# A change to a kernel

A Trainium2 kernel in raw Bass. Each change is traced through the code before it is run; then its result is given, and at the end why.

## The inputs

From the reference program:

~~~python
D_MODEL = 2048
BATCH = 1
SEQ = 256
DEPTH = 2
EPS = 1e-6
M_WIDTH = D_MODEL // 4
M_HEAD_DIM = 128
M_HEADS = M_WIDTH // M_HEAD_DIM
M_CHUNK = 128
M_CONV = 4
S_WIDTH = D_MODEL // 4
S_GROUP = 16
S_GROUPS = S_WIDTH // S_GROUP
S_STATE = 64
S_DT_MIN = 0.001
S_DT_MAX = 0.1
N_WIDTH = D_MODEL - M_WIDTH - S_WIDTH
N_HEAD_DIM = 128
N_HEADS = N_WIDTH // N_HEAD_DIM
N_KV_HEADS = N_HEADS // 4
CMP_BLOCK = 32
CMP_STRIDE = 16
CMP_HIDDEN = N_HEAD_DIM
SLC_BLOCK = 64
SLC_TOPK = 16
WINDOW = 512
Q_BLOCK = 128
ROPE_THETA = 10000.0
NEG_INF = -1e30
FORCED_SCORE = 1e9
D_FF = ((8 * D_MODEL // 3 + 127) // 128) * 128
FFN_CONV = 3
PROJ_SIZES = (2 * M_WIDTH, M_WIDTH, M_WIDTH, M_HEADS, M_HEADS, S_WIDTH, N_WIDTH, 6 * N_KV_HEADS * N_HEAD_DIM, 3 * N_HEADS)
D_PROJ = 4 * M_WIDTH + 2 * M_HEADS + S_WIDTH + N_WIDTH + 6 * N_KV_HEADS * N_HEAD_DIM + 3 * N_HEADS
kernel_name = "hybrid_mlstm_s5_nsa_trunk"
~~~

The reference program's inputs, by name, type and shape:

~~~text
x: float32 [1, 256, 2048]
c: float32 [1, 2048]
positions: int32 [1, 256]
w_ada: float32 [2, 2048, 12288]
b_ada: float32 [2, 12288]
g_pre_mix: float32 [2, 2048]
g_post_mix: float32 [2, 2048]
g_pre_ffn: float32 [2, 2048]
g_post_ffn: float32 [2, 2048]
w_in: float32 [2, 2048, 5152]
w_out: float32 [2, 2048, 2048]
m_conv_w: float32 [2, 4, 1024]
m_conv_b: float32 [2, 1024]
m_i_bias: float32 [2, 4]
m_f_bias: float32 [2, 4]
m_norm_g: float32 [2, 4, 128]
s_lam_re: float32 [2, 32, 64]
s_lam_im: float32 [2, 32, 64]
s_log_dt: float32 [2, 32]
s_b_re: float32 [2, 32, 64, 16]
s_b_im: float32 [2, 32, 64, 16]
s_c_re: float32 [2, 32, 16, 64]
s_c_im: float32 [2, 32, 16, 64]
s_d: float32 [2, 512]
s_w_glu: float32 [2, 512, 512]
s_b_glu: float32 [2, 512]
n_cmp_pos: float32 [2, 2, 32, 128]
n_cmp_w1: float32 [2, 2, 4096, 128]
n_cmp_w2: float32 [2, 2, 128, 128]
f_w_up: float32 [2, 2048, 11008]
f_conv_w: float32 [2, 3, 5504]
f_conv_b: float32 [2, 5504]
f_w_down: float32 [2, 5504, 2048]
~~~

## The kernel

This version passes the check below. Parts that the changes do not touch are left out, as marked.

~~~python
import numpy as np
import concourse.bass as bass
from concourse import mybir
from concourse.alu_op_type import AluOpType as ALU
from contextlib import ExitStack
F32 = mybir.dt.float32
F32R = mybir.dt.float32r
I32 = mybir.dt.int32
BF16 = mybir.dt.bfloat16
ACT = mybir.ActivationFunctionType
AX = mybir.AxisListType
P = 128
D, SEQ, DEPTH = 2048, 256, 2
EPS = 1e-6
KT = D // P
# ... lines 16 to 22 left out
SC = 2 * S_GROUP
SL = 4
# ... lines 25 to 30 left out
CW = 32
CG = P // CW
DFF = ((8 * D // 3 + 127) // 128) * 128
FT = DFF // P
# ... lines 35 to 43 left out
CH = KT * P // 2
# ... lines 45 to 64 left out
C_UP = C_OUT + 2 * KT
C_DOWN = C_UP + 4 * FT
# ... lines 67 to 80 left out
T_O, T_U, T_Q, T_KV, T_QK, T_V = 0, 4, 8, 16, 28, 36
NPROJ = 40
T_KC, T_VC, T_KS, T_VS, T_KW, T_VW = (T_KV + 2 * j for j in range(6))
W_S5 = NPROJ
# ... lines 85 to 92 left out
CMP_TILE, IN_TILE, OUT_TILE, GLU_TILE, MB_TILE = 10, 18, 22, 32, 35
# ... lines 94 to 124 left out
AW = 1024
AU = 6 * D // AW
# ... lines 127 to 142 left out
for _name, _w in (("g_pre_mix", KT), ("g_post_mix", KT), ("g_pre_ffn", KT), ("g_post_ffn", KT), ("m_conv_w", 32),
# ... lines 144 to 152 left out
for _name, _w in (("ident", P), ("ones", P), ("inv_freq", 1), ("half_pi", 1), ("quarter", 1), ("eps", 1), ("magic", 1),
                  ("rot", P), ("mask", 2 * P), ("mask_t", P), ("cmp_mask", TT * NC), ("cmp_valid", TT * NC),
# ... lines 155 to 159 left out
def trunk(nc, x, c_cols, pos, consts, aux_d, ada_d, ada_b, glu_d, stream, out):
    with ExitStack() as ctx:
        def sb(name, shape, dt=F32):
            return ctx.enter_context(nc.sbuf_tensor(name, shape, dt))
        xs = sb("xs", [P, TT, D])
        at_xs = nc.sbuf_base - TT * D * 4
        side = nc.alloc_sbuf_tensor_at("side", [P, TT * D], F32, offset=at_xs, align_bytes=32)
        scratch = sb("scratch", [P, 2 * KT * SEQ])
        at = nc.sbuf_base - 2 * KT * SEQ * 4
        hT = nc.alloc_sbuf_tensor_at("hT", [P, KT, 2, SEQ], F32R, offset=at, align_bytes=32)
        hT_hi, hT_lo = hT[:, :, 0, :], hT[:, :, 1, :]
        mix = sb("mix", [P, NMIX, SEQ])
        mix_lo = nc.alloc_sbuf_tensor_at("mix_lo", [P, KT, SEQ], F32R, offset=nc.sbuf_base - NMIX * SEQ * 4, align_bytes=32)
        ring = sb("ring", [P, RING, CH])
        w_hi = sb("w_hi", [P, SPLIT, CH], F32R)
        at_hi = nc.sbuf_base - SPLIT * CH * 4
        ada_hi = nc.alloc_sbuf_tensor_at("ada_hi", [P, SPLIT * CH], F32, offset=at_hi, align_bytes=32)
        w_lo = sb("w_lo", [P, SPLIT, CH], F32R)
        at_lo = nc.sbuf_base - SPLIT * CH * 4
        ada_lo = nc.alloc_sbuf_tensor_at("ada_lo", [P, SPLIT * CH], F32, offset=at_lo, align_bytes=32)
        x_hi = sb("x_hi", [P, 2, SEQ], F32R)
        cmp_s = nc.alloc_sbuf_tensor_at("cmp_s", [P, 2 * SEQ], F32, offset=nc.sbuf_base - 2 * SEQ * 4, align_bytes=32)
        ff_a = nc.alloc_sbuf_tensor_at("ff_a", [P, 2, SEQ], F32, offset=nc.sbuf_base - 2 * SEQ * 4, align_bytes=32)
# ... lines 183 to 188 stand in the diff
        aux = sb("aux", [P, A_W])
        cst = sb("cst", [P, K_W])
        rope_c = sb("rope_c", [P, SEQ])
        rope_s = sb("rope_s", [P, SEQ])
        mod = sb("mod", [P, 3, KT])
        mod2 = sb("mod2", [P, 3, KT])
        modA = sb("modA", [P, KT])
        gg = sb("gg", [P, KT])
        ada_b_c = sb("ada_b_c", [P, DEPTH * AU * UG])
        fold = sb("fold", [P, CW])
        unit_b = sb("unit_b", [P, P], BF16)
        causal_b = sb("causal_b", [P, P], BF16)
# ... lines 201 to 212 left out
        gt_d = nc.dram_tensor("gate_rows", (DEPTH, 2, D), F32).ap()
# ... lines 214 to 217 left out
        ps = ctx.enter_context(nc.psum_tensor("ps", [P, 8, 512], F32))
# ... lines 219 to 221 left out
        def K(name, a=None, b=None, p=P):
            o, w = K_OFF[name]
            return cst[0:p, o + (a or 0):o + (w if b is None else b)]
        ident, ones = K("ident"), K("ones")
        class Signal:
            def __init__(self, name, per_layer=None):
                self.sem = ctx.enter_context(nc.semaphore(name))
                self.per_layer = per_layer
                self.given = 0
            def by(self, ins, n=1):
                self.given += n
                ins.then_inc(self.sem, n)
                return ins
            def wait(self, eng, l, k):
                eng.wait_ge(self.sem, l * self.per_layer + k)
            def chain(self, eng, l, ins):
                self.by(ins)
                eng.wait_ge(self.sem, self.given)
        def sem(name):
            return ctx.enter_context(nc.semaphore(name))
        cst_in, cst_rest, x_in, c_in, pos_in = sem("cst_in"), sem("cst_rest"), sem("x_in"), sem("c_in"), sem("pos_in")
        aux_in = sem("aux_in")
        ring_full = [sem(f"ring_full{s}") for s in range(RING)]
        ada_full = [sem(f"ada_full{s}") for s in range(ASLOT)]
        out_done = [sem(f"out_done{t}") for t in range(TT)]
        w_used = sem("w_used")
        x_kept, x_back = sem("x_kept"), sem("x_back")
        x_root = sem("x_root")
        gain_in = sem("gain_in")
        hi_ready = sem("hi_ready")
        raw_free = sem("raw_free")
        head_used = sem("head_used")
        head_w_full = [sem(f"head_w_full{s}") for s in range(HS)]
        cmp_full = sem("cmp_full")
        xt_ready, sh_ready = sem("xt_ready"), sem("sh_ready")
        xhi_ready, xlo_ready = sem("xhi_ready"), sem("xlo_ready")
        head_full = [sem(f"head_full{s}") for s in range(HEAD_SLOTS)]
        b_in, bias_tr, bias_ready = sem("b_in"), sem("bias_tr"), sem("bias_ready")
        ada_step, ada_sum = sem("ada_step"), sem("ada_sum")
        mod_ready = sem("mod_ready")
# ... lines 262 to 268 stand in the diff
        dve = Signal("dve")
        act = Signal("act")
        x_ready = Signal("x_ready", 4)
        xn_ready = sem("xn_ready")
        h_tr = Signal("h_tr", 16)
        modA_ready = Signal("modA_ready", 2)
        h_hi = Signal("h_hi", 2 * KT)
        h_tmp = Signal("h_tmp", 2 * (8 - len(H_BY_ACT)))
        h_lo = Signal("h_lo", 16)
        y_done, y_sq = Signal("y_done", 2 * sum(Y_PARTS) - 2), Signal("y_sq", 2 * sum(Y_PARTS))
        half_sq = Signal("half_sq", 2)
# ... lines 280 to 285 stand in the diff
        gate_ev = Signal("gate_ev", 2)
        s5_pd, s5_pa = Signal("s5_pd", 3), Signal("s5_pa", 4)
        s5_turn, s5_tab = Signal("s5_turn", 2), Signal("s5_tab", 2)
        s5_u = Signal("s5_u", 1)
        s5_pow = Signal("s5_pow", UT)
        s5_bt, s5_bt_ev, s5_dd = Signal("s5_bt", 1), Signal("s5_bt_ev", 1), Signal("s5_dd", 1)
        s5_pb = Signal("s5_pb", UT)
        s5_tr, s5_tr_ev = Signal("s5_tr", UT), Signal("s5_tr_ev", UT)
        s5_own, s5_own_ev = Signal("s5_own", UT), Signal("s5_own_ev", UT)
        s5_zero = Signal("s5_zero", 1)
        st_in, st_out, st_own = sem("st_in"), sem("st_out"), sem("st_own")
# ... lines 297 to 319 left out
        ff_tap, ff_conv, ff_gelu, ff_mul = sem("ff_tap"), sem("ff_conv"), sem("ff_gelu"), sem("ff_mul")
        ff_side, ff_sum = sem("ff_side"), sem("ff_sum")
        every = [v for v in list(locals().values()) if isinstance(v, Signal)]
        S5T = mix[:, W_S5:W_S5 + 16, :]
        s5_u2, s5_cos, s5_sin, s5_dec = (
            S5T[:, 4 * i:4 * i + 4, :].rearrange("p a b -> p (a b)").rearrange("p (j n) -> p j n", j=ST) for i in range(4))
        gt_row = mix[:, W_S5 + 4:W_S5 + 12, :].rearrange("p a b -> p (a b)")
# ... lines 327 to 341 left out
        xT = mix[:, W_S5:W_S5 + KT, :]
# ... lines 343 to 345 left out
        def x_out(j):
            k = j % KT - X_TWICE
            if k >= 0:
                return hT[:, KT - X_KEPT // 2 + k // 2, k % 2, :], mix_lo[:, K_OUT[j % KT], :]
            return x_hi[:, j % 2, :], x_lo[:, j % 2, :]
        def y_count(n, t, q):
            return n * TT * Y_PARTS[0] + t * Y_PARTS[n] + q + 1
        def y_wait(eng, l, n, t, q):
            if t == TT - 1 and q == Y_PARTS[n] - 1:
# ... lines 355 to 360 stand in the diff
            return (TT * XN_PARTS + (TT * XN_PARTS - XN_FAR) * joint_count(l, n)) if l or n else 0
        def held(t):
            return mix[:, t:t + 4, :].rearrange("p a b -> p (a b)")
        def head_w(c):
            s = c % HS
            return ring[:, s, :] if s < RING else held((3 * KT // 2, KT // 2, 3 * KT // 4)[s - RING])
        def raw(l, n):
            if l == 0 and n < CMP_HELD:
                return held((W_S5 + 4, W_S5 + 8, W_S5 + 12, KT // 2, 3 * KT // 4)[n])
# ... lines 370 to 374 left out
        def mod_col(u):
            u = u % AU
            m, at = (mod2, (u - 4) * UG) if 4 <= u < 10 else (mod, (u + 2) % AU * UG)
# ... lines 378 to 384 left out
        blk_all = side[:, 0:2 * CB * CW].rearrange("p (v s w) -> p v s w", v=2, s=CB)
# ... lines 386 to 398 left out
        m_dt = [pair(W_S5), hflat[:, 512:1024]]
        m_swb = [pair(W_S5 + 2), hflat[:, 1536:2048]]
# ... lines 401 to 419 left out
        def _(sp):
# ... lines 421 to 423 left out
            def load(l, at, src):
# ... lines 425 to 438 left out
                to = ring[:, s, :]
                if at in RING_RAW[l][R_GLU:]:
                    to = to.rearrange("p (k n) -> p k n", k=4)
                sp.dma_start(to, src).then_inc(ring_full[s], 16)
# ... lines 443 to 508 left out
        def _(pool):
            def wait(sem_, value):
                value = value if isinstance(value, int) else pool.to_reg(value)
                pool.wait_ge(c_in, 16)
                pool.wait_ge(sem_, value)
            def unit(u):
                if not isinstance(u, int):
                    u = nc.s_assert_within(u, 0, DEPTH * AU - 1)
# ... lines 517 to 569 left out
        def _(pe):
# ... lines 571 to 577 left out
            def norm_transposes(l, n):
                for t in range(TT):
                    for b in range(8):
# ... lines 581 to 586 left out
                        for k in range(2):
                            m = pe.transpose(ps[:, b, k * SEQ + t * P:k * SEQ + (t + 1) * P],
                                             xn[:, t, (2 * b + k) * P:(2 * b + k + 1) * P], ident)
                        if t == TT - 1:
                            h_tr.by(m)
            def busy_until_scaled(l, n):
                x_half.wait(pe, l, 2 * n + 1)
                for i in range(9):
                    pe.matmul(ps[:, 0, 0:SEQ], ident, cst[:, 0:SEQ], start=True, stop=True)
# ... lines 596 to 668 left out
            for b in range(4):
                m = pe.matmul(ps[:, b, :], K("ones", p=1), c_row[:, b * 512:(b + 1) * 512], start=True, stop=True)
            m.then_inc(c_spread, 1)
            pe.wait_ge(b_in, 32)
            pe.transpose(ps[:, 4, 0:P], b_row[:, 0:P], ident)
            pe.transpose(ps[:, 4, P:P + 64], b_row[0:64, P:2 * P], K("ident", 0, 64, 64)).then_inc(bias_tr, 1)
# ... lines 675 to 677 left out
            def head_products(k):
                h_hi.wait(pe, 0, k + 1)
                for j in range(HT):
                    c = HG * (k // 2) + j // HW
                    if k % 2 == 0 and j % HW == 0:
                        pe.wait_ge(head_w_full[c % HS], c // HS * 16 + 16)
                    bank, off = head_tile(0, j)
                    o = j % HW * 2 * P + k % 2 * P
                    m = pe.matmul(ps[:, bank, off:off + SEQ], head_w(c)[:, o:o + P], h_f[:, k % HF, :],
                                  start=k == 0 and j % 2 == 0, stop=k == KT - 1 and j % 2 == 1)
                    if k == KT - 1:
                        m.then_inc(w_used, 2)
                    elif k % 2 and j % HW == HW - 1:
# ... lines 691 to 696 stand in the diff
                def s5_b_transposes():
                    pe.wait_ge(cst_rest, 16)
                    pe.wait_ge(aux_in, l * 16 + 16)
                    for part, name in ((0, "s_b_re"), (1, "s_b_im")):
                        for ut in range(UT):
                            m = pe.transpose(ps[:, s5_bank + part, ut * P:(ut + 1) * P], A(name, ut * P, (ut + 1) * P), ident)
                    s5_bt.by(m)
                def s5_in_weights(ut):
                    s5_pb.wait(pe, l, ut + 1)
# ... lines 706 to 712 left out
                    for part in range(2):
                        for q in range(SQ):
                            m = pe.transpose(ps[:, s5_bank + part, q * P:(q + 1) * P],
                                             pw_b[:, part, q, :, :].rearrange("p k c -> p (k c)"), ident)
                    s5_tr.by(m)
                def s5_own_weights(ut):
# ... lines 719 to 726 left out
                    for q in range(SQ):
# ... lines 728 to 733 left out
                        m = pe.matmul(ps[0:SC, own_bank, q * P:q * P + SC], ident[:, qs], s5_skip(ut)[:, qs],
# ... lines 735 to 765 left out
                def compress(i):
# ... lines 767 to 772 left out
                    for j in range(8):
                        pos_i = 8 * qr + j
                        g = pos_i % CG * CW
                        m = pe.matmul(ps[g:g + CW, 5, 0:P], blk_all[:, v, pos_i, :], raw(l, R_CMP + i)[:, j * P:(j + 1) * P],
# ... lines 777 to 790 left out
                def v_tokens(a):
# ... lines 792 to 794 left out
                    for h in range(2):
                        for s in range(2):
                            m = pe.transpose(ps[:, 4, (2 * h + s) * P:(2 * h + s + 1) * P],
                                             mix[:, (T_VS, T_VW)[a] + h, s * P:(s + 1) * P], ident)
                    vt_mm.by(m)
                def m_tokens(ck):
# ... lines 801 to 805 left out
                    for h in range(MH):
                        m = pe.transpose(ps[:, 7, h * P:(h + 1) * P], mix[:, T_V + h, ck * P:(ck + 1) * P], ident)
# ... lines 808 to 821 left out
                def select(bank, r, ck):
# ... lines 823 to 825 left out
                    for h in range(MH):
                        m_last[0] = pe.matmul(ps[:, bank, h * P:(h + 1) * P], K("sel", h * P, (h + 1) * P, 4),
# ... lines 828 to 832 left out
                        m_last[0] = pe.matmul(ps[:, bank, h * P:(h + 1) * P], mix[:, T_QK + 4 + h, ck * P:(ck + 1) * P],
                                              mix[:, T_QK + h, ck * P:(ck + 1) * P], start=True, stop=True)
                def gate_columns():
                    in_ev.wait(pe, l, N_G + 1)
                    for t in range(TT):
                        m = pe.transpose(ps[:, 7, 32 * t:32 * t + 24], sg24[:, t * P:(t + 1) * P], K("ident", 0, 24, 24))
                    sg_mm.by(m)
                def scores(n):
                    g, qt, kind = ITEMS[n]
# ... lines 842 to 848 stand in the diff
                    for h in range(GQ):
                        q = mix[:, T_Q + GQ * g + h, qt * P:(qt + 1) * P]
                        if kind == 0:
                            m = pe.matmul(ps[:, 2, h * 16:h * 16 + NC], q, kcT[:, g * NC:(g + 1) * NC],
                                          start=True, stop=True)
                        else:
                            kt = (T_KS if kind == 1 else T_KW) + g
                            nk = (qt + 1) * P
                            pe.matmul(ps[:, 2 + h // 2, (h % 2) * SEQ:(h % 2) * SEQ + nk], q, mix[:, kt, 0:nk],
                                      start=h % 2 == 0, stop=False)
                            if h % 2:
                                m = pe.matmul(ps[:, 2 + h // 2, :].rearrange("p (c s) -> p c s", c=2)[:, :, qt * P:(qt + 1) * P],
                                              unit_b[:, :], causal_b[:, :].unsqueeze(1).to_broadcast([P, 2, P]),
                                              start=False, stop=True)
                    ns_s.by(m)
                def weights_t(n):
# ... lines 865 to 872 left out
                    for s in range(1 if kind == 0 else qt + 1):
                        for h in range(GQ):
                            if kind == 0:
                                m = pe.transpose(ps[0:NC, 4, h * P:(h + 1) * P], pr[:, n % 2, h, 0:NC], ident)
                            else:
                                m = pe.transpose(ps[:, 4 + s, h * P:(h + 1) * P], pr[:, n % 2, h, s * P:(s + 1) * P], ident)
# ... lines 879 to 902 left out
                for n in range(0 if l else HT, NT):
# ... lines 904 to 936 left out
                        if n == OUT_AT[i]:
                            s5_out(*divmod(i, 3))
                    if n == ITEM_TILE - 2:
                        v_tokens(0)
                    if n == ITEM_TILE:
                        v_tokens(1)
                    if 0 <= n - ITEM_TILE < NI:
                        scores(n - ITEM_TILE)
                    if 0 <= n - ITEM_TILE - 1 < NI:
# ... lines 946 to 951 stand in the diff
                        glu_z.wait(pe, l, 4)
                        mg_d.wait(pe, l, 2)
                        for ck in range(2):
                            pe.transpose(ps[:, 7, 4 * ck:4 * ck + 4], rows(3, ck * P, (ck + 1) * P), K("ident", 0, 4, 4))
                        m_row.wait(pe, l, 1)
                        for ck in range(2):
                            m = pe.transpose(ps[:, 7, 8 + 4 * ck:12 + 4 * ck], rows(0, ck * P, (ck + 1) * P), K("ident", 0, 4, 4))
                        mb_mm.by(m)
                    if n == NT - 2:
                        select(2, 6, 0)
                    if n == NT - 1:
                        mc_a.wait(pe, l, 2)
                        ns_e.wait(pe, l, NI)
# ... lines 965 to 1018 left out
                def m_back(ck, bank):
                    m_h.wait(pe, l, ck + 1)
                    for h in range(MH):
                        m = pe.transpose(ps[:, bank, h * P:(h + 1) * P], m_hb[:, h * P:(h + 1) * P], ident)
                    m_tr.by(m)
                vt_ev.wait(pe, l, 4)
                for h in range(MH):
                    m = pe.transpose(ps[:, 7, h * P:(h + 1) * P], mix[:, T_QK + 4 + h, 0:P], ident)
# ... lines 1027 to 1094 left out
                        m.then_inc(w_used, 1)
                def up(i, k):
                    for col in range(2):
                        c = S_UP + 4 * k + 2 * col
                        wide_proj(l * NS + i * BODY + c, c, (2 * k + col) % FREE,
                                  l * (FREE + 2 * FT) + i * 10 + (2 * k + col + 1))
                first_up()
                for k in range(1, 5):
                    up(0, k)
# ... lines 1104 to 1110 stand in the diff
                    to_tokens(l * NS + i * BODY + c, l * NXS + i * 10 + (X_OUT + k), c, k if peeled else k + 2,
                              (l + 1) * (FREE + 2 * FT) if peeled and k == 0 else None)
                for k in range(10):
                    down(0, k, peeled=True)
                with pe.Fori(1, 4) as i:
                    for k in range(10):
                        down(i, k)
                down(4, 0)
                last_to_tokens(l, (l + 1) * NS - 4, (l + 1) * NXS - 2, NS - 4, FT - 2)
        @block.scalar
        def _(s):
# ... lines 1122 to 1130 left out
            s.activation(ada_b_c[:, :], ps[:, 4, 0:DEPTH * AU * UG], ACT.Copy).then_inc(bias_ready, 1)
# ... lines 1132 to 1136 left out
            for l in range(DEPTH):
                def w_head(c, i=0, used=True, l=l):
# ... lines 1139 to 1142 left out
                    s.activation(w_hi[:, c % SPLIT, :], ring[:, at % RING, :], ACT.Copy).then_inc(hi_ready, 1)
                def x_head(k, t, used=None, flip=0):
# ... lines 1145 to 1147 left out
                    s.activation(x_hi[:, (k + flip) % 2, :], src, ACT.Copy).then_inc(xhi_ready, 1)
                def x_head_out(j):
# ... lines 1150 to 1155 left out
                    s.activation(x_out(j)[0], mtile(K_OUT[j % KT]), ACT.Copy).then_inc(xhi_ready, 1)
                def first_root(t):
                    x_sq.by(s.activation(junk, xs[:, t, :], ACT.Square, accum_out=stat[:, t:t + 1]))
                    x_sq.wait(s, 0, t + 1)
                    rstd.by(s.activation(stat[:, 2 + t:3 + t], stat[:, t:t + 1], ACT.Sqrt, bias=K("eps"), scale=1.0 / D))
                def square_y(n, t, q):
# ... lines 1162 to 1166 left out
                    if q == 0:
                        before = K("eps") if n else half_sum[:, 2 + t:3 + t]
# ... lines 1169 to 1172 left out
                    else:
                        act.chain(s, l, s.activation(col, col, ACT.Identity, bias=before, scale=1.0 / D))
# ... lines 1175 to 1184 left out
                def first_half(t):
# ... lines 1186 to 1190 left out
                    act.chain(s, l, s.activation(half_sum[:, 2 + t:3 + t], half_sum[:, t:t + 1], ACT.Identity,
                                                 bias=K("eps"), scale=1.0 / D))
                def joint(n, ln, c):
                    last = Y_PARTS[n] - 1
                    s.activation(half_sum[:, 7:8], K("eps"), ACT.Sqrt)
# ... lines 1196 to 1216 left out
                def h_evac(n, heads):
                    modA_ready.wait(s, l, n + 1)
                    for b in range(8):
                        if b in heads:
                            w_head(heads[b])
                        h_tr.wait(s, l, 8 * n + b + 1)
                        for k in (2 * b, 2 * b + 1):
                            src = ps[:, b, k % 2 * SEQ:(k % 2 + 1) * SEQ]
                            if b in H_BY_ACT:
                                s.activation(h_t[:, k, :], src, ACT.Identity, bias=modw(n + 1)[:, 1, k:k + 1],
                                             scale=modA[:, k:k + 1])
# ... lines 1228 to 1235 stand in the diff
                if l:
                    h_evac(0, {1: 1, 2: 2, 4: 3})
                def head_scaled(t):
                    s.wait_ge(x_root, t + 1)
                    for i in range(XN_PARTS):
                        part = slice(i * D // XN_PARTS, (i + 1) * D // XN_PARTS)
                        s.activation(xn[:, t, part], xs[:, t, part], ACT.Identity, scale=stat[:, 4 + t:5 + t]).then_inc(xn_ready, 1)
                def head_turned(b):
                    h_tr.wait(s, 0, b + 1)
                    s.activation(xT[:, 2 * b:2 * b + 2, :].rearrange("p a b -> p (a b)"), ps[:, b, :], ACT.Copy
# ... lines 1246 to 1257 left out
                def in_tile(n):
# ... lines 1259 to 1272 left out
                    else:
# ... lines 1274 to 1277 left out
                        if n2 is not None:
                            to = rp_buf(n2)[:, t - ROPE_TILES[n2], :]
# ... lines 1280 to 1283 left out
                            s.activation(to[0:64, :], ps[64:P, bank, off:off + SEQ], ACT.Copy, scale=-scale)
                            s.activation(to[64:P, :], ps[0:64, bank, off:off + SEQ], ACT.Copy, scale=scale)
                        in_ev.by(s.activation(mix[:, t, :], src, ACT.Copy, scale=scale))
                def blocks(kv):
# ... lines 1288 to 1292 left out
                    s.activation(blk_all[:, kv, :, 0:CW:CW - 1], e, ACT.Copy)
                    t = (T_KC, T_VC)[kv]
                    x4 = mix[:, t:t + NKV, :].rearrange("p h (n s) -> p s h n", s=CS)
                    for hf in range(2):
                        b = s.activation(blk[:, kv, hf * CS:(hf + 1) * CS, :, :], x4[:, :, :, hf:hf + NC], ACT.Copy)
                    blk_ready.by(b)
                def tables(n):
                    t = (s5_sin, s5_cos)[n]
                    s5_turn.wait(s, l, n + 1)
                    s5_tab.by(s.activation(t, t, ACT.Sin, scale=-TWO_PI_IN, bias=K("half_pi") if n else 0.0))
                def s5_tokens(k):
                    if k == 0:
                        in_ev.wait(s, l, 4)
                    for q in range(SQ):
                        u = mix[SC * q:SC * (q + 1), T_U:T_U + 4, :].rearrange("p a (n s) -> p a n s", s=SL)
                        m = s.activation(s5_u2[SC * k:SC * (k + 1), q::SQ, :], u[:, :, :, SL - 1 - k], ACT.Copy)
# ... lines 1309 to 1314 left out
                def s5_b_columns():
                    s5_bt.wait(s, l, 1)
                    s.activation(A("s_b_re"), ps[:, s5_bank, :], ACT.Copy)
                    s5_bt_ev.by(s.activation(A("s_b_im"), ps[:, s5_bank + 1, :], ACT.Copy))
# ... lines 1319 to 1324 left out
                def s5_skips():
                    for ut in range(UT):
                        m = s.activation(s5_skip(ut), ident, ACT.Identity, scale=A("s_d", ut, ut + 1))
                    s5_dd.by(m)
                def in_weights(ut):
# ... lines 1330 to 1332 left out
                    s.activation(pw_in[:, 0, :], ps[:, s5_bank, :], ACT.Copy)
                    s5_tr_ev.by(s.activation(pw_in[:, 1, :], ps[:, s5_bank + 1, :], ACT.Copy))
                    s5_tr_ev.wait(s, l, ut + 1)
                    to = slice(ut % 2 * 512, ut % 2 * 512 + 512)
                    s.dma_start(d_in[l, :, ut // 2, :, to].rearrange("r p x -> p r x"), pw_in).then_inc(st_in, 16)
                def out_weights(ut):
# ... lines 1339 to 1341 left out
                    to = slice(ut % 2 * 512, ut % 2 * 512 + 512)
                    for part in range(2):
                        s.dma_start(d_out[l, part, ut // 2, :, to].rearrange("p (j x) -> p j x", j=SQ),
                                    pw_c[:, part, :, 1:SL + 1, :].rearrange("p j k c -> p j (k c)")).then_inc(st_out, 16)
                def own_weights(ut):
# ... lines 1347 to 1352 left out
                    for k in range(SL):
                        n = (k + 1) * SC
                        m = s.activation(pw_own[SC * k:SC * (k + 1), :, P - n:P], src[:, :, 0:n], ACT.Copy)
# ... lines 1356 to 1359 left out
                def s5_gelu(h):
                    raw_used.wait(s, l, R_OUT + 3 * h + 3)
                    y = ps[:, 6 - h, :].rearrange("p (u q n) -> p u q n", u=2, q=SQ)
                    for q in range(SQ):
                        to = mix[SC * q:SC * (q + 1), T_U + 2 * h:T_U + 2 * h + 2, :].rearrange("p a (n s) -> p a n s", s=SL)
                        for k in range(SL):
                            m = s.activation(to[:, :, :, k], y[SC * k:SC * (k + 1), :, q, :], ACT.Gelu_apprx_tanh)
# ... lines 1367 to 1378 left out
                def weights_out(n):
# ... lines 1380 to 1383 left out
                    if kind == 0:
                        ns_pt.by(s.activation(pt[0:NC, 0, :], ps[0:NC, 4, :], ACT.Copy))
                    else:
                        ns_pt.by(s.activation(pt[:, 0:qt + 1, :], ps[:, 4:4 + qt + 1, :], ACT.Copy))
                def heads_out(n):
                    g, qt, kind = ITEMS[n]
                    ns_o.wait(s, l, n + 1)
                    ns_y.by(s.activation(mix[:, T_Q + GQ * g:T_Q + GQ * (g + 1), qt * P:(qt + 1) * P],
                                         ps[:, 6, :].rearrange("p (h t) -> p h t", h=GQ), ACT.Copy))
# ... lines 1393 to 1398 left out
                def compress_part(i):
# ... lines 1400 to 1402 left out
                    ch_p.by(s.activation(cmp_part, ps[:, 5, 0:P], ACT.Copy))
# ... lines 1404 to 1406 left out
                if l == 0:
# ... lines 1408 to 1410 left out
                    for sg in (x_near, x_bias):
                        sg.given += TT
                        s.sem_inc(sg.sem, TT)
# ... lines 1414 to 1441 left out
                for n in range(0 if l else HT, NT):
# ... lines 1443 to 1481 left out
                    if n == N_G + 2:
                        sg_mm.wait(s, l, 1)
                        sg_ev.by(s.activation(gates_t[:, :, :], ps[:, 7, 0:64].rearrange("p (t n) -> p t n", t=2)[:, :, 0:24],
                                              ACT.Copy))
                    if n == CMP_TILE + N_CMP + 2:
                        cc_mm.wait(s, l, 1)
                        cc_ev.by(s.activation(kcT, ps[:, 4, 0:30], ACT.Copy))
                        cc_ev.by(s.activation(vct[:, :, :].rearrange("p h e -> p (h e)"), ps[0:NC, 4, 256:512], ACT.Copy))
# ... lines 1490 to 1492 left out
                    if n in (ITEM_TILE - 2, ITEM_TILE):
# ... lines 1494 to 1496 left out
                        vt_ev.by(s.activation(vtok[:, a, :, :, :].rearrange("p h s e -> p (h s e)"), ps[:, 4, :], ACT.Copy))
# ... lines 1498 to 1500 left out
                        exps(n - ITEM_TILE)
                    if n - ITEM_TILE - 2 in (2, 5, 8, 11):
                        heads_out(n - ITEM_TILE - 2)
                    if n == ITEM_TILE + 1:
                        gate_ev.wait(s, l, 2)
                        act.chain(s, l, s.activation(rows(2), rows(1), ACT.Abs))
                        act.chain(s, l, s.activation(rows(2), rows(2), ACT.Exp, scale=-1.0))
                        mg_a.by(s.activation(rows(2), rows(2), ACT.Ln, bias=1.0))
                    if n == ITEM_TILE + 4:
# ... lines 1510 to 1518 stand in the diff
                            qk_cv.wait(s, l, 4 * i + 4)
                            t = T_QK + 4 * i
                            mc_a.by(s.activation(mix[:, t:t + 4, :], mix[:, t:t + 4, :], ACT.Silu))
                    if GLU_TILE <= n < GLU_TILE + 2:
                        glu_gate(n - GLU_TILE)
                    if n == MB_TILE:
                        mb_mm.wait(s, l, 1)
                        mb_ev.by(s.activation(bcol[:, :, :].rearrange("p c h -> p (c h)"), ps[:, 7, 0:16], ACT.Copy))
                    if n in (NT - 3, NT - 2):
                        ck = n - NT + 3
                        vt_mm.wait(s, l, 3 + ck)
                        vt_ev.by(s.activation(vm[:, ck, :, :].rearrange("p h e -> p (h e)"), ps[:, 7, :], ACT.Copy))
                def piece(j):
                    if j + AHEAD < 2 * KT:
                        w_head(S_OUT + j + AHEAD)
                    if j + 2 < X_OUT:
                        x_head_out(j + 2)
                def m_root(ck, bank):
                    m_inv.wait(s, l, ck + 1)
                    for h in range(MH):
# ... lines 1539 to 1543 left out
                    m_rs.by(s.activation(m_q[ck], m_ssq[ck], ACT.Sqrt, bias=K("eps"), scale=1.0 / HD))
# ... lines 1545 to 1552 left out
                m_cev.by(s.activation(m_C, ps[:, 7, :], ACT.Copy))
                m_cev.by(s.activation(m_n[:, 0:MH], ps[:, 2, 0:MH], ACT.Copy))
# ... lines 1555 to 1583 left out
                def side(i, k, col):
# ... lines 1585 to 1587 left out
                    s.activation((ff_a, ff_u)[col][:, k % 2, :], ps[:, (2 * k + col) % FREE, SEQ:2 * SEQ], ACT.Copy
                                 ).then_inc(ff_side, 1)
                def up(i, k, first=False, last=False):
                    c = S_UP + 4 * k + AHEAD
                    w_head(c, i)
                    if not first:
                        gelu(i, k - 1)
                    w_head(c + 1, i)
                    side(i, k, 0)
                    w_head(c + 2, i)
                    tap(i, k)
# ... lines 1599 to 1604 stand in the diff
                    up(0, k, k == 0)
                with s.Fori(1, 8) as i:
                    for k in range(5):
                        up(i, k)
                for k in range(3):
                    up(8, k, last=k == 2)
# ... lines 1611 to 1617 stand in the diff
                    if last:
                        x_head(k, i * 10 + (k + 2), l * NS + i * BODY + (S_DOWN + 2 * k + 2), 1)
                    w_head(c + 1, i)
                    if not last:
                        x_head(k, i * 10 + (k + 2), l * NS + i * BODY + (S_DOWN + 2 * k + 2), 1)
                for k in range(10):
                    down(0, k)
                gate_spread(1)
                with s.Fori(1, 4) as i:
# ... lines 1627 to 1631 left out
        def _(v):
# ... lines 1633 to 1655 left out
            for g in range(0, P, CW):
                v.tensor_copy(fold[g:g + CW, 0:CW - 1], ident[g:g + CW, g + 1:g + CW]).then_inc(fold_rows, 1)
                v.wait_ge(fold_rows, g // CW + 1)
# ... lines 1659 to 1661 left out
            pro(ts(mix[:, 0, :], mix[:, 0, :], K("inv_freq"), None, ALU.mult, ALU.bypass))
# ... lines 1663 to 1667 left out
            v.sem_inc(mod_ready, HEAD_UNITS)
# ... lines 1669 to 1675 left out
            def ada_finish(u, col):
# ... lines 1677 to 1680 left out
                tt(col, col, b, ALU.add).then_inc(mod_ready, 1)
# ... lines 1682 to 1687 left out
            for l in range(DEPTH):
                step = lambda ins: dve.chain(v, l, ins)
                def scaled(n, t, ln):
                    rstd.wait(v, ln, 4 * n + t + 1)
                    dve.by(v.reciprocal(stat[:, 4 + t:5 + t], stat[:, 2 + t:3 + t]))
                    v.wait_ge(dve.sem, dve.given)
# ... lines 1694 to 1701 left out
                def norm_gain(n, gain, l=l):
                    v.wait_ge(mod_ready, l * AU + (4 if n == 0 else 10))
                    modA_ready.by(stt(modA[:, :], modw(n + 1)[:, 2, :], 1.0, A(gain), ALU.add, ALU.mult))
                def norm_in(n, rests):
                    modA_ready.wait(v, l, n + 1)
                    for b in range(8):
# ... lines 1708 to 1710 left out
                        if b not in H_BY_ACT:
# ... lines 1712 to 1714 left out
                            h_tmp.chain(v, l, w)
# ... lines 1716 to 1721 left out
                def x_rest(k, t, n, flip=0):
                    v.wait_ge(xhi_ready, n + 1)
                    to = (k + flip) % 2
                    tt(x_lo[:, to, :], mtile(t), x_hi[:, to, :].bitcast(F32), ALU.subtract).then_inc(xlo_ready, 1)
# ... lines 1726 to 1773 left out
                def gate_gain(n, gain):
                    gg_ready.by(tt(gg[:, :], modw(n)[:, 0, :], A(gain), ALU.mult))
# ... lines 1776 to 1834 left out
                at_ = K("steps", 0, SN).unsqueeze(1).to_broadcast([P, ST, SN])
# ... lines 1836 to 1913 left out
                def gate_chain():
# ... lines 1915 to 1918 left out
                    for ck in range(2):
                        a, b = ck * P, (ck + 1) * P
                        g = v.tensor_tensor_scan(rows(7, a, b), K("ones", p=4), rows(1, a, b), 0.0, ALU.mult, ALU.add)
# ... lines 1922 to 1941 left out
                def masked(n):
# ... lines 1943 to 1948 left out
                    if kind == 0:
                        s3 = ps[:, 2, 0:64].rearrange("p (h s) -> p h s", h=GQ)[:, :, 0:NC]
                        m3 = K("cmp_mask", qt * NC, (qt + 1) * NC)
# ... lines 1952 to 1955 left out
                def weighted(n):
# ... lines 1957 to 1967 left out
                    if kind == 0:
                        step(tt(p3, p3, w3, ALU.mult))
                        ok = K("cmp_valid", qt * NC, (qt + 1) * NC).unsqueeze(1).to_broadcast([P, GQ, nk])
# ... lines 1971 to 1973 left out
                def m_decay(ck):
# ... lines 1975 to 1978 left out
                    for h in range(MH):
                        hs = slice(h * P, (h + 1) * P)
                        d = stt(m_dt[ck][:, hs], ps[:, 2, hs], bcol[:, ck, h:h + 1], K("mask_t"), ALU.add, ALU.add)
# ... lines 1982 to 1991 left out
                if l == 0:
# ... lines 1993 to 2009 left out
                            head_rest(n // 4 - 2)
                        if n in HEAD_B:
                            s5_weights_b(HEAD_B.index(n))
                        if n in HEAD_C:
                            s5_weights_c(HEAD_C.index(n))
                    head_rest(6)
                    head_rest(7)
                    s5_weights_c(len(HEAD_OWN))
                    h_tmp.given += 8 - len(H_BY_ACT)
# ... lines 2019 to 2026 stand in the diff
                        u = U_IN[l] + j // ACH
                        ada_chunk(u, j % ACH)
                        if j % ACH == ACH - 1:
                            ada_finish(u, mod_col(u))
                    ada_done[0] = n
                for k in range(0 if l else HT - 2, NT):
                    if 0 <= k - ITEM_TILE < NI:
                        masked(k - ITEM_TILE)
                    w_rest(2 * k + AHEAD)
# ... lines 2036 to 2045 left out
                    if 0 <= k - ITEM_TILE < NI:
                        mixer_ada(min(ada_share(l, k - 1) + (2 if k in (GT_SLOT, GT_SLOT + 2) else 1), ada_share(l, k)))
# ... lines 2048 to 2074 left out
                    if k == GT_SLOT:
                        v.wait_ge(mod_ready, l * AU + 6)
                        gate_gain(0, "g_post_mix")
# ... lines 2078 to 2098 left out
                        o = A_OFF["m_norm_g"][0] + h
                        yt = mix[:, T_O + h, ck * P:(ck + 1) * P]
                        d = stt(yt, ps[:, bank, h * P:(h + 1) * P], aux[:, o:o + 1], yt, ALU.mult, ALU.mult)
                    m_out.by(d)
                def piece(j):
                    if j:
                        mixer_ada(ada_done[0] + (ADA_PIECE[l][j - 1] if j <= len(ADA_PIECE[l]) else 0))
                    if j + AHEAD < 2 * KT:
                        w_rest(S_OUT + j + AHEAD)
# ... lines 2108 to 2113 stand in the diff
                m_decay(1)
                m_kt.wait(v, l, 1)
                for h in range(MH):
                    hs = slice(h * P, (h + 1) * P)
                    d = ts(m_kwb[:, hs], ps[:, 7, hs], m_dt[0][:, h * P + P - 1:h * P + P], SCALE, ALU.mult, ALU.mult)
                m_kw.by(d)
                piece(0)
                m_inverse(0, 6)
                piece(1)
# ... lines 2123 to 2168 left out
                def up(i, k, first=False, ada=None, to=modf, at=0, last=False):
                    c = S_UP + 4 * k + AHEAD
                    w_rest(c, i)
                    if not first:
                        gated(i, k - 1)
                    w_rest(c + 1, i)
                    summed(i, k, 0)
                    w_rest(c + 2, i)
                    conv(i, k)
                    if last:
                        x_rest(0, 0, l * NXS + X_OUT, 1)
                    w_rest(c + 3, i)
                    summed(i, k, 1)
                    if ada is not None:
                        u = ada + U_UP[l]
                        if k < 4:
                            for j in range(4 * k, 4 * k + 4):
                                ada_chunk(u, j)
                        else:
                            ada_finish(u, to[:, bass.ds((ada - at) * UG, UG)])
                for k in range(5):
                    up(0, k, k == 0, 0)
                with v.Fori(1, min(N_UP[l], 6)) as i:
                    for k in range(5):
                        up(i, k, False, i)
                if N_UP[l] == 8:
                    with v.Fori(6, 8) as i:
                        for k in range(5):
                            up(i, k, False, i, mod2f, 6)
                else:
# ... lines 2199 to 2210 stand in the diff
                    if last:
                        x_rest(k, i * 10 + (k + 2), l * NXS + i * 10 + (X_OUT + k + 2), 1)
                    w_rest(c + 1, i)
                    if not last:
                        x_rest(k, i * 10 + (k + 2), l * NXS + i * 10 + (X_OUT + k + 2), 1)
                for i in range(4):
                    for k in range(10):
                        down(i, k)
                        for j in range(ACH * N_DOWN[l] * (10 * i + k) // 40, ACH * N_DOWN[l] * (10 * i + k + 1) // 40):
# ... lines 2220 to 2228 left out
        wrong = [(str(sg.sem), sg.given, sg.per_layer) for sg in every if sg.per_layer and sg.given != DEPTH * sg.per_layer]
        assert not wrong, wrong
ROPE_TILES = [T_KC, T_KS, T_KW, T_Q, T_Q + 2, T_Q + 4, T_Q + 6]
# ... lines 2232 to 2241 left out
GT_SLOT = 33
def _columns(a, n):
    return a.reshape(a.shape[0], n, P).transpose(0, 2, 1)
def _weights(i):
# ... lines 2246 to 2262 left out
    up = out[:, C_UP:C_DOWN].reshape(DEPTH, FT, 2, 2, P, CH)
    for branch in range(2):
        up[:, :, branch] = columns(i["f_w_up"], branch * DFF, FT).reshape(DEPTH, FT, 2, P, CH)
    out[:, C_DOWN:] = rows(i["f_w_down"], FT)
    return out.reshape(DEPTH * CHUNKS, P, CH)
def _params(i):
# ... lines 2269 to 2272 left out
    for n in ("g_pre_mix", "g_post_mix", "g_pre_ffn", "g_post_ffn"):
# ... lines 2274 to 2297 left out
def _constants():
# ... lines 2299 to 2303 left out
    put("ident", np.eye(P))
# ... lines 2305 to 2309 left out
    put("mask", np.concatenate([np.zeros((P, P)), np.where(r[None] <= r[:, None], 0.0, NEG)], 1))
# ... lines 2311 to 2346 left out
~~~

## The check

Each version is built for the chip and then run in the instruction-level simulator with its race detector on. The run must end, and the outputs must be finite and agree with the reference within bounds. A version can fail by a data race, a semaphore race, a deadlock, NaN or inf, wrong values, a read of memory that it has not written, or a refusal by the build. The simulator fills memory that was never written with NaN and refuses most reads of bytes that still belong to an earlier tile.

## Change 1, to the kernel above

~~~diff
--- before.py
+++ after.py
@@ -183,6 +183,7 @@
         posi = nc.alloc_sbuf_tensor_at("posi", [P, SEQ], I32, offset=nc.sbuf_base - 2 * SEQ * 4, align_bytes=32)
         x_lo = sb("x_lo", [P, 2, SEQ], F32R)
         ff_u = nc.alloc_sbuf_tensor_at("ff_u", [P, 2, SEQ], F32, offset=nc.sbuf_base - 2 * SEQ * 4, align_bytes=32)
+        gg_rows = nc.alloc_sbuf_tensor_at("gg_rows", [KT, P], F32, offset=nc.sbuf_base - 2 * SEQ * 4, align_bytes=32)
         sg24 = nc.alloc_sbuf_tensor_at("sg24", [3 * NH, SEQ], F32, offset=nc.sbuf_base - 2 * SEQ * 4, align_bytes=32)
         ada_w = sb("ada_w", [P, ASLOT, AW])
         cs_row = sb("cs_row", [P, D])
@@ -262,7 +263,6 @@
         c_spread = sem("c_spread")
         cs_ready, rope_dve, rope_act = sem("cs_ready"), sem("rope_dve"), sem("rope_act")
         fold_rows = sem("fold_rows")
-        causal_ready = sem("causal_ready")
         raw_used = Signal("raw_used", NRAW)
         x_sq = Signal("x_sq", 4)
         rstd = Signal("rstd", 8)
@@ -280,6 +280,7 @@
         x_half, x_near, x_bias = Signal("x_half", 4), Signal("x_near", 4), Signal("x_bias", 4)
         xn_far, far_root = sem("xn_far"), sem("far_root")
         gg_ready = Signal("gg_ready", 2)
+        gg_turned = Signal("gg_turned", 2)
         gt_out, gt_in = sem("gt_out"), sem("gt_in")
         in_ev = Signal("in_ev", NT)
         qk_cv = Signal("qk_cv", 8)
@@ -355,6 +356,8 @@
                 eng.wait_ge(w_used, l * NS + (S_UP if n == 0 else NS))
             else:
                 y_done.wait(eng, l, y_count(n, t, q) - n)
+        def gate_rows_at(n):
+            return ps[0:KT, 5, 0:P] if n else ps[0:KT, (GT_SLOT + 2) % 2, SEQ:SEQ + P]
         def joint_count(l, n):
             return 2 * l + n - 1
         def xn_count(l, n):
@@ -691,6 +694,9 @@
                         m.then_inc(head_used, 1)
             for l in range(DEPTH):
                 s5_bank = 2 if l else 6
+                def gate_turned(n):
+                    gg_ready.wait(pe, l, n + 1)
+                    gg_turned.by(pe.transpose(gate_rows_at(n), gg[:, :], ident))
                 if l:
                     busy_until_scaled(l - 1, 1)
                     norm_transposes(l, 0)
@@ -842,7 +848,7 @@
                     if n:
                         ns_e.wait(pe, l, n)
                     else:
-                        pe.wait_ge(causal_ready, 2)
+                        pe.wait_ge(fold_rows, P // CW + 2)
                         s5_bv.wait(pe, l, 2)
                         cc_ev.wait(pe, l, 2)
                         rp_d.wait(pe, l, 7)
@@ -946,6 +952,8 @@
                         weights_t(n - ITEM_TILE - 1)
                     if 0 <= n - ITEM_TILE - 2 < NI:
                         weighted_sum(n - ITEM_TILE - 2)
+                    if n == GT_SLOT + 2:
+                        gate_turned(0)
                     if GLU_TILE <= n < GLU_TILE + 2:
                         glu(n - GLU_TILE)
                     if n == MB_TILE:
@@ -1104,7 +1112,9 @@
                 with pe.Fori(1, 8) as i:
                     for k in range(5):
                         up(i, k)
-                for k in range(3):
+                up(8, 0)
+                gate_turned(1)
+                for k in range(1, 3):
                     up(8, k)
                 def down(i, k, peeled=False):
                     c = S_DOWN + 2 * k
@@ -1228,8 +1238,10 @@
                             h_hi.by(s.activation(hT_hi[:, k, :], src, ACT.Identity, bias=modw(n + 1)[:, 1, k:k + 1],
                                                  scale=modA[:, k:k + 1]))
                 def gate_row(n):
-                    gg_ready.wait(s, l, n + 1)
-                    s.dma_start(gt_d[l, n, :].rearrange("(k p) -> p k", p=P), gg[:, :], allow_slow_non_contiguous=True).then_inc(gt_out, 16)
+                    to = mix[0:KT, W_S5 + 3, 0:P] if n else gg_rows[:, :]
+                    gg_turned.wait(s, l, n + 1)
+                    act.chain(s, l, s.activation(to, gate_rows_at(n), ACT.Copy))
+                    s.dma_start(gt_d[l, n, :].rearrange("(k p) -> k p", p=P), to).then_inc(gt_out, 16)
                 def gate_spread(n):
                     s.wait_ge(gt_out, (2 * l + n + 1) * 16)
                     s.dma_start(gt_row, gt_d[l, n, :].partition_broadcast(P)).then_inc(gt_in, 16)
@@ -1510,9 +1522,9 @@
                         mg_d.wait(s, l, 2)
                         m_row.by(s.activation(rows(0), rows(5), ACT.Exp, scale=-1.0))
                         m_row.by(s.activation(rows(2, P), rows(4, P), ACT.Exp, scale=-1.0, bias=rcol[:, 0:1]))
-                    if n == GT_SLOT + 1:
+                    if n == GT_SLOT + 2:
                         gate_row(0)
-                    if n == GT_SLOT + 3:
+                    if n == GT_SLOT + 4:
                         gate_spread(0)
                     if n == N_V + 2:
                         for i in range(2):
@@ -1599,6 +1611,7 @@
                     if last:
                         s.wait_ge(ff_mul, (l + 1) * (FREE + FT) - 1)
                         x_head(0, 0, flip=1)
+                        gate_row(1)
                     w_head(c + 3, i)
                     side(i, k, 1)
                 for k in range(5):
@@ -1611,7 +1624,6 @@
                 gelu(8, 2)
                 x_head(1, 1, flip=1)
                 s.wait_ge(ff_mul, (l + 1) * (FREE + FT))
-                gate_row(1)
                 def down(i, k, last=False):
                     c = S_DOWN + 2 * k + AHEAD
                     w_head(c, i)
@@ -2019,8 +2031,8 @@
                     v.sem_inc(h_tmp.sem, 8 - len(H_BY_ACT))
                 if l == 0:
                     v.wait_ge(cst_rest, 16)
-                    v.tensor_copy(unit_b[:, :], ident).then_inc(causal_ready, 1)
-                    v.tensor_copy(causal_b[:, :], K("mask", P, 2 * P)).then_inc(causal_ready, 1)
+                    v.tensor_copy(unit_b[:, :], ident).then_inc(fold_rows, 1)
+                    v.tensor_copy(causal_b[:, :], K("mask", P, 2 * P)).then_inc(fold_rows, 1)
                 ada_done = [0]
                 def mixer_ada(n):
                     for j in range(ada_done[0], n):
@@ -2108,6 +2120,7 @@
                     if j + 2 < X_OUT:
                         x_rest_out(j + 2)
                 ns_y.wait(v, l, 4)
+                v.wait_ge(gt_out, (2 * l + 1) * 16)
                 for j in range(2):
                     x_rest(j, K_OUT[j], l * NXS + j)
                 m_weights(0, 3)
@@ -2199,12 +2212,13 @@
                     with v.Fori(N_UP[l], 8) as i:
                         for k in range(5):
                             up(i, k)
+                v.wait_ge(mod_ready, (l + 1) * AU)
+                gate_gain(1, "g_post_ffn")
                 for k in range(3):
                     up(8, k, last=k == 2)
                 gated(8, 2)
                 v.wait_ge(ff_mul, (l + 1) * (FREE + FT))
                 x_rest(1, 1, l * NXS + X_OUT + 1, 1)
-                gate_gain(1, "g_post_ffn")
                 def down(i, k, last=False):
                     c = S_DOWN + 2 * k + AHEAD
                     w_rest(c, i)
~~~

### Trace

1. Hunks in order.
- `gg_rows` [KT, P] is added at `sbuf_base - 2*SEQ*4`, over `x_lo`, `ff_u` and `sg24`.
- Semaphore `causal_ready` is removed.
- Signal `gg_turned` is added, 2 per layer.
- `gate_rows_at(n)`: n=0 gives bank (33+2)%2 = 1, columns 256..383. n=1 gives bank 5, columns 0..127. Both use partitions 0..15.
- PE `gate_turned(n)` waits `gg_ready` and transposes `gg`.
- `scores(0)` now waits `fold_rows >= P//CW + 2`.
- PE calls `gate_turned(0)` at tile 35.
- PE calls `gate_turned(1)` after `up(8, 0)`.
- ACT `gate_row` copies PSUM to `gg_rows` (n=0) or `mix[0:16, 43, 0:128]` (n=1), then issues a DMA to `gt_d`.
- `gate_row(0)` moves from tile 34 to 35, and `gate_spread(0)` from 36 to 37.
- `gate_row(1)` moves into the last ACT `up`; the old call is removed.
- The `unit_b` and `causal_b` copies increment `fold_rows`.
- DVE waits `gt_out >= (2l+1)*16` before `x_rest`.
- `gate_gain(1)` moves before `up(8, ·)`, behind `mod_ready >= (l+1)*AU`.

2. `fold_rows`. P//CW = 4. The prologue runs g = 0, 32, 64, 96 and waits for 1, 2, 3, 4, each right after its own increment. The two copies then give 5 and 6, and PE waits 6. Can different increments meet that wait? Six increments exist in the printed lines, all on DVE, and 6 needs all of them. The earlier waits are passed before increments 5 and 6 issue. In layer 1 the value stays at 6. Closed by `v.wait_ge(fold_rows, g // CW + 1)`.

3. Counts. `gg_turned` gets two increments per layer, 4 = DEPTH·2, so the final assert holds. `gt_out` reaches 16, 32, 48, 64. The DVE waits are 16 and 48, met by `gate_row(0)` of each layer. Can two DMAs on `gt_out` be in flight together? `gate_spread(n)` on ACT waits for the full count before the next `gate_row` is issued, so they cannot.

4. Legality and values. The transpose takes `gg` [128,16] from SBUF and writes [16,128] fp32 to PSUM from partition 0. `gate_columns` has the mirrored shape and `ps[0:NC, 4, ...]` from `pr[..., 0:NC]` has the same one. Row k, column p holds `gg[p,k]`. The view `(k p) -> k p` stores it at k·128+p, which is where `(k p) -> p k` put it. `act.chain` waits for the copy before the DMA reads it. `gg_rows` has one writer and one reader, both under that name. No new SBUF space is used.

5. `gate_turned(0)`, bank 1. At tile 35 PE has issued that tile's projection, then waits `gg_ready >= 2l+1`, given by DVE at k = 33. Does that deadlock? DVE's slot 33 needs PE work from tiles up to about 35's projection, which comes earlier in PE's stream, so no cycle shows in the printed lines. Does the transpose hit a bank ACT is reading? The form (GT_SLOT+2)%2 matches a two-bank alternation by tile number. `in_tile` reads `ps[:, bank, off:off+SEQ]`, but its bank and offset are in omitted lines. The Trainium skill, "PSUM — Partial Sum Buffer", states that two engines on one bank and quadrant collide even at disjoint columns.
If tile 35 sits in bank 1, ACT's `in_tile(35)` comes before `gate_row(0)` in its slot. It may then be released by the projection's completion while PE still waits on `gg_ready` or transposes. `gg_turned` orders only the later copy. The release wait of `in_tile` and its position in the loop (lines 1259–1277, 1443–1481) are left out, so this overlap can be neither confirmed nor closed.

6. Reuse of bank 1. Tile 37 would overwrite bank 1. A PE wait on `in_ev` for tile 35 covers `in_tile(35)`, but `gate_row(0)` is printed after the omitted top of the ACT loop and no printed PE line waits on its copy. A wait covering `in_tile(36)` would follow it in ACT's FIFO. The deciding wait is in lines 904–936, left out.

7. `gg_rows` over `sg24` and `x_lo`. `sg24` is read by `gate_columns` on PE. The transpose that signals `gg_turned` is later in PE order when N_G+2 < 35. `gates_t` is copied at N_G+2, and N_G is not printed. The same page states that matmuls complete in program order, so the copy follows those reads. The next writer is `x_rest` into `x_lo`, and the new wait `gt_out >= (2l+1)*16` sits directly before it. For l=1, earlier `x_lo` readers are the layer-0 down matmuls, which precede the transpose on PE. Closed.

8. `gt_row` timing. The spread moves from tile 36 to 37. It writes tiles 44..51 later than before, and its readers use `gt_in`, whose count is unchanged. A later write is safe against earlier users. `m_dt` and `m_swb` use pairs at 40 and 42, below tile 44.

9. `gate_gain(1)`. AU = 12. Layer 0 waits `mod_ready >= 12` and layer 1 waits 24. `mod_col` sends u = 10, 11 to `mod` at offsets 0 and UG, the FFN gate row. All `ada_finish` calls of `up` lie in trips i ≤ 7, and `up(8, k)` has `ada=None`. The counter therefore cannot grow between the new position and the old one, and the old `gate_gain(1)` already needed units 10 and 11. The wait can be met. It also closes the same-engine read after the last `ada_finish`. Overwriting `gg` is safe: its reader, `gate_turned(0)`, precedes `gt_out`, which DVE has waited for. The next layer's `gate_gain(0)` comes after DVE work that depends on PE's down phase.

10. `gate_turned(1)`, bank 5. `up` uses banks (2k+col) % FREE. FREE is not printed; with five k per trip inside `Fori` it must divide 10, and FREE = 5 gives banks 0..4, leaving 5 outside. DVE gives `gg_ready` after its `up(7,4)`, which needs PE no further than `up(7,4)` and the chunks ahead, so there is no cycle. Does `down(0,0)` overwrite bank 5 before ACT copies it? The peeled call waits for (l+1)·(FREE+2·FT), the last up evacuation, which depends on `side(8,2,1)`. That instruction follows `gate_row(1)`, whose copy is chained. This ordering closes the suspicion.

11. `mix` tile 43 for n=1. FT = 43, so the FFN activations fill 43 tiles, read through `mtile`. If these are 0..42, tile 43 is free, and `gt_row` starts at 44. The mapping is left out. The next writer of tile 43 is layer 1's `s5_tokens`, into `s5_u2`, after `gt_in` and hence after `gt_out`.

12. Weighing. Counts, shapes, values and the SBUF overlays close on printed lines, and no certain fault appears. The riskiest new access is the transpose into bank 1, columns 256..383, at tile 35. Its reader is ordered by `gg_turned.wait(s, l, n + 1)`. Its relation to `in_tile(35)` and tile 37 rests on omitted lines, so a race there is possible but not shown. The forecast is a pass, with a PSUM data race as the likeliest alternative.

Verdict before the run: it passes the check (chance of passing: 57 in 100).

### Result

The version failed with a data race.

~~~text
PsumBankConflict: PSUM bank conflict (core 0): Activation READ(ps) and the earlier PE WRITE(ps) both use PSUM bank 1, partitions 0-31, and nothing orders them: the earlier instruction is PE instruction #1743 and engine Activation is only synchronized with PE instructions through #1731.
Prior Instruction I-3847 :  PE Matmult wait:S[gg_ready]>=1 out=[dt.float32@ps_set+768:[[4096, 16], [1, 128]]] in=[dt.float32@cst_set:[[1601, 128], [1, 128]], dt.float32@gg_set:[[16, 128], [1, 16]]] start_tensor_calc=True stop_tensor_calc=True is_transpose=True tile_size=(128, 32) tile_position=(0, 0)  update:S[gg_turned]++1
Current Instruction I-12117 : ACT Activation wait:S[w_used]>=72 out=[dt.float32@mix_set+9728:[[14336, 128], [1, 256]]] in=[dt.float32@ps_set+512:[[4096, 128], [1, 256]], 0, 1, 0] func=ActivationFunctionType.Copy  update:S[in_ev]++1
~~~

## Trying a fix

Step 5 found it. PE #1743 is `gate_turned(0)`, at `ps_set+768`. ACT's copy waits `w_used` 72, likely tile 35, and reads `ps_set+512`. The repair needs an `in_ev` wait before the transpose, and, for step 6's reuse, a `gt_out` wait before tile 37.

~~~diff
--- before.py
+++ after.py
@@ -954,5 +954,8 @@
                         weighted_sum(n - ITEM_TILE - 2)
                     if n == GT_SLOT + 2:
+                        in_ev.wait(pe, l, n + 1)
                         gate_turned(0)
+                    if n == GT_SLOT + 3:
+                        pe.wait_ge(gt_out, (2 * l + 1) * 16)
                     if GLU_TILE <= n < GLU_TILE + 2:
                         glu(n - GLU_TILE)
~~~

The count 36 likely includes tile 35's copy, which the message shows needing PE only through #1731, so waiting before #1743 should not deadlock. `gt_out` follows the chained PSUM copy and protects bank 1 before tile 37 without another semaphore. The risks are a different `in_ev` numbering, a cycle through left-out lines in slot 36, or a hidden fault in the FFN half. A pass is more likely. Chance of passing: 80 in 100.

The patched version passed the check.

The run confirms that the two waits together remove the report with no deadlock; it was not run on a chip. The fault is cured by real order and the turned gate row is kept. PE gives up running past tile 35's evacuation before the transpose. No run tried either wait without the other, so the need for the `gt_out` wait is not shown: it rests on a guess at left-out lines, and it waits for the DMA's completion where bank 1's reuse needs only the copy. The `in_ev` count also rests on left-out lines, though `w_used` 72 at 2 per tile fits tile 35 as the 36th.

## Why change 1 failed

The deciding rule comes from the Trainium skill, "PSUM — Partial Sum Buffer": two engines on one bank and quadrant at once collide even at disjoint columns. `gg_turned` orders only the later copy in `gate_row`. Before the change the evacuation met no such write, since `gg` left by DMA from SBUF.

On a chip an overlap would raise status 1004 and could give the reader wrong data; not run.

The trace in hindsight. Step 5 named the pair and the rule, then stopped: "this overlap can be neither confirmed nor closed." Step 12 turned that into a pass, calling the race "possible but not shown". That left room for an omitted wait to order `in_tile(35)` against the transpose.

The printed lines made that unlikely, though they did not exclude it. The diff gives the transpose one wait, `gg_ready`, a DVE signal raised at `k == GT_SLOT`, two slots earlier. The only added wait on `gg_turned` is in `gate_row`, printed after the top of the ACT loop. Omitted lines are unchanged, so they could not have been written for the new instruction. The bank of tile 35 was not printed, but `(GT_SLOT + 2) % 2` pointed to it. The forecast should have been a failure by a PSUM data race in bank 1.

Step 6's suspicion about tile 37 reusing bank 1 was not reported. The patched version adds a wait there, so its pass does not show whether the omitted lines already ordered that reuse. Step 10's FREE = 5 remains an assumption.

To carry over. When a change adds a PE write into a PSUM bank and quadrant that another engine also reads or writes, find what orders that write against each of those accesses, in the diff or in the code already there. A wait before the new write's own reader does not by itself order the write after an earlier evacuation, and disjoint columns in one bank and quadrant give no protection.
